# A change to a kernel

A Trainium2 kernel in Tile for eight cores. Each change is traced through the code before it is run; then its result is given, and at the end why.

## The inputs

From the reference program:

~~~python
D_MODEL = 1024
BATCH = 1
SEQ = 256
DEPTH = 1
MOBA_HEADS = 8
MOBA_HEAD_DIM = 64
MOBA_BLOCK = 256
MOBA_TOPK = 3
MOBA_Q_CHUNK = 64
DIFF_HEADS = 4
DIFF_HEAD_DIM = 64
ATTN_Q_BLOCK = 128
ROPE_THETA = 10000.0
N_GROUPS = 4
EXPERTS_PER_GROUP = 8
N_EXPERTS = N_GROUPS * EXPERTS_PER_GROUP
EXPERT_TOPK = 2
D_EXPERT = 512
NORM_EPS = 1e-6
NEG_INF = -1e30
MOBA_WIDTH = MOBA_HEADS * MOBA_HEAD_DIM
DIFF_QK_WIDTH = DIFF_HEADS * 2 * DIFF_HEAD_DIM
DIFF_V_WIDTH = DIFF_HEADS * 2 * DIFF_HEAD_DIM
_SEGMENTS = (MOBA_WIDTH, MOBA_WIDTH, MOBA_WIDTH, DIFF_QK_WIDTH, DIFF_QK_WIDTH, DIFF_V_WIDTH, D_MODEL, D_MODEL)
IN_WIDTH = sum(_SEGMENTS)
IN_SPLITS = tuple(int(s) for s in np.cumsum(_SEGMENTS)[:-1])
kernel_name = 'hybrid_moba_diffattn_hmoe_adaln'
_drawn_inputs = setup_float32
def setup_float32(seed: int = 0) -> dict:
    key = jax.random.key(0)
    ks = jax.random.split(key, 24)
    D = D_MODEL
    def nrm(k, shape, scale):
        return jax.random.normal(k, shape, jnp.float32) * scale
    return {
        'x': nrm(ks[0], (BATCH, SEQ, D), 1.0),
        'c': nrm(ks[1], (BATCH, D), 1.0),
        'w_ada': nrm(ks[2], (DEPTH, D, 6 * D), 0.5 * D ** -0.5),
        'b_ada': nrm(ks[3], (DEPTH, 6 * D), 0.02),
        'norm1_g': 1.0 + nrm(ks[4], (DEPTH, D), 0.02),
        'w_in': nrm(ks[5], (DEPTH, D, IN_WIDTH), D ** -0.5),
        'lambda_q1': nrm(ks[6], (DEPTH, DIFF_HEAD_DIM), 0.1),
        'lambda_k1': nrm(ks[7], (DEPTH, DIFF_HEAD_DIM), 0.1),
        'lambda_q2': nrm(ks[8], (DEPTH, DIFF_HEAD_DIM), 0.1),
        'lambda_k2': nrm(ks[9], (DEPTH, DIFF_HEAD_DIM), 0.1),
        'diff_subln_g': 1.0 + nrm(ks[10], (DEPTH, 2 * DIFF_HEAD_DIM), 0.02),
        'w_proj_moba': nrm(ks[11], (DEPTH, MOBA_WIDTH, D), MOBA_WIDTH ** -0.5),
        'w_proj_diff': nrm(ks[12], (DEPTH, DIFF_V_WIDTH, D), DIFF_V_WIDTH ** -0.5),
        'w_out': nrm(ks[13], (DEPTH, D, D), D ** -0.5),
        'norm2_g': 1.0 + nrm(ks[14], (DEPTH, D), 0.02),
        'w_group': nrm(ks[15], (DEPTH, D, N_GROUPS), D ** -0.5),
        'b_group': nrm(ks[16], (DEPTH, N_GROUPS), 0.01),
        'w_expert': nrm(ks[17], (DEPTH, D, N_EXPERTS), D ** -0.5),
        'b_expert': nrm(ks[18], (DEPTH, N_EXPERTS), 0.01),
        'w_gate': nrm(ks[19], (DEPTH, N_EXPERTS, D, D_EXPERT), D ** -0.5),
        'w_up': nrm(ks[20], (DEPTH, N_EXPERTS, D, D_EXPERT), D ** -0.5),
        'w_down': nrm(ks[21], (DEPTH, N_EXPERTS, D_EXPERT, D), D_EXPERT ** -0.5),
        'final_g': 1.0 + nrm(ks[22], (D,), 0.02),
    }
def setup_float32(seed=0):
    import zlib
    import numpy as np
    out = dict(_drawn_inputs(seed))
    spreads = {}
    factors = {'b_ada': 2.98,
     'norm1_g': 7.835,
     'lambda_q1': 64.0,
     'lambda_k1': 5.392,
     'lambda_q2': 4.232,
     'lambda_k2': 8.0,
     'diff_subln_g': 8.0,
     'norm2_g': 5.443,
     'b_group': 8.0,
     'b_expert': 8.0,
     'final_g': 8.065}
    for name, (base, spread) in spreads.items():
        noise = np.random.default_rng([zlib.crc32(name.encode()), seed]).standard_normal(out[name].shape)
        drawn = base * np.exp(spread * noise) if base else spread * noise
        out[name] = jnp.asarray(drawn.astype(out[name].dtype))
    for name, factor in factors.items():
        out[name] = (out[name] * factor).astype(out[name].dtype)
    return out
def setup_inputs():
    return {k: jnp.asarray(v).astype(jnp.bfloat16) for k, v in setup_float32(0).items()}
~~~

## The kernel

This version passes the check below. Parts that the changes do not touch are left out, as marked.

~~~python
import numpy as np
from concourse import mybir, bass
from concourse.masks import make_identity, make_causal_mask, make_upper_triangular
AX = ("core_a", "core_b", "hbm")
GROUPS = [list(range(8))]
f32 = mybir.dt.float32
f16 = mybir.dt.float16
bf = mybir.dt.bfloat16
ALU = mybir.AluOpType
ACTF = mybir.ActivationFunctionType
XAX = mybir.AxisListType.X
def input_shard_spec():
    return {
        "w_ada": (None, AX, None),
        "c": (None, AX),
        "w_group": (None, AX, None),
        "w_expert": (None, AX, None),
        "w_gate": (None, AX, None, None),
        "w_up": (None, AX, None, None),
        "w_down": (None, AX, None, None),
    }
def bc(ap, axis, n):
    a = ap.unsqueeze(axis)
    shape = list(a.shape)
    shape[axis] = n
    return a.broadcast_to(shape)
def rope_consts():
    inv = 1.0 / (10000.0 ** (np.arange(0, 64, 2, dtype=np.float32) / 64))
    ang = np.arange(256, dtype=np.float32)[None, :] * inv[:, None].astype(np.float32)
    cos, sin = np.cos(ang), np.sin(ang)
    return np.stack([cos, sin], 1).astype(np.float32)
def kernel(tc, ins, outs):
    nc = tc.nc
    V, A, G, PE, SP = nc.vector, nc.scalar, nc.gpsimd, nc.tensor, nc.sync
    out = outs[0]
    def mm(o, l, r, s, e):
        return nc.tensor.matmul(o, l, r, start=s, stop=e)
    def exchange(pairs, **kw):
        with tc.collective(replica_groups=GROUPS, shared_outs=[d[:] for d, _ in pairs], sems=len(pairs)) as cc:
            incs = [cc.remote_dma_broadcast_einops(d[:], s[:], remote_sem=cc.sems[i], **kw) for i, (d, s) in enumerate(pairs)]
            for i, (d, s) in enumerate(pairs):
                cc.wait_inc(cc.sems[i], incs[i], acquire=[d[:]])
    with tc.sbuf_pool(name="sbo", bufs=1) as sbo, tc.sbuf_pool(name="sb", bufs=1) as sb, tc.psum_pool(name="ps", bufs=1) as ps:
        _n = [0]
        KB = 1024
        CAP, TOP = 64, 256
        place = {
            "wp": 0, "xg": 0, "ysp0": 4 * KB,  "ysp4": 6 * KB, "ysp6": 7 * KB, "yrp0": 8 * KB, "yrp4": 10 * KB, "yrp6": 11 * KB, "hid": 12 * KB, "fs": 14 * KB,
            "wo": 16 * KB, "ye0": 16 * KB, "ye1": 18 * KB, "sg": 20 * KB, "fo": 24 * KB, "Sg": 28 * KB, "Sw": 29 * KB, "SwT": 30 * KB, "fgb": 31 * KB,
            "hh": 32 * KB, "hl": 36 * KB, "mg": 32 * KB, "x2": 34 * KB, "h2": 35 * KB, "h2h": 36 * KB, "hs0": 37 * KB, "hs1": 38 * KB,
            "ada": 40 * KB, "weu3": 40 * KB, "H0": 48 * KB, "H1": 50 * KB,
            "xs": 53 * KB, "hf": 16 * KB, "weg3": 53 * KB,
            "wi": 61 * KB, "wed3": 61 * KB,
        }
        def T(shape, dt, name):
            _n[0] += 1
            if name in place:
                return sbo.tile(shape, dt, name=f"{name}_{_n[0]}", tag=f"{name}_{_n[0]}", offset=place[name])
            return sb.tile(shape, dt, name=f"{name}_{_n[0]}", tag=f"{name}_{_n[0]}")
        def P(tag, shape, dt=f32):
            _n[0] += 1
            return ps.tile(shape, dt, name=f"p{tag}_{_n[0]}", tag=tag)
        def after(x, *ys):
            for y in ys:
                tc.add_manual_dep(x.ins, y.ins.name, mybir.DependencyInfo(mybir.DependencyClass.NoSync, mybir.DependencyReason.DATA), reason="order")
        pid = SP.partition_id()
        A.preload_act_table_set("natural_log_exp_and_others")
        eps = T([128, 1], f32, "eps")
        V.memset(eps[:], 1e-6)
        def rsqrt(o, i, scale):
            A.activation(o, i, ACTF.Ln, scale=scale, bias=eps[:])
            A.activation(o, o, ACTF.Exp, scale=-0.5)
        chain = []
        def load(o, i, back=None):
            d = SP.dma_start(out=o, in_=i)
            if back:
                if len(chain) >= back:
                    tc.add_manual_dep(d.ins, chain[-back].ins.name, mybir.DependencyInfo(mybir.DependencyClass.Sync, mybir.DependencyReason.DATA), reason="pace")
                chain.append(d)
            return d
# ... lines 81 to 93 left out
        for j0, j1 in ((0, 4), (4, 8)):
            rows = win[0, 128 * j0:128 * j1, :].rearrange("(k p) c -> p k c", p=128)
            for i, sg_ in enumerate((0, 3, 1, 4, 2)):
                load(wi[:, j0:j1, i, :], rows[:, :, bass.ds(pid * 64 + 512 * sg_, 64)])
            load(wi[:, j0:j1, 5:7, :].rearrange("p k a c -> p k (a c)"), rows[:, :, bass.ds((pid // 2) * 128 + 2560, 128)])
# ... lines 99 to 109 left out
        wrl = T([128, 36], bf, "wrl")
        fgr = T([8, 128], bf, "fgr")
        small = [(wrl[:, 0:4], ins["w_group"][0]), (wrl[:, 4:36], ins["w_expert"][0])]
        small += [(lams[:, i, :], ins[n][:, :]) for i, n in enumerate(("lambda_q1", "lambda_k1", "lambda_q2", "lambda_k2"))]
        small += [(xo[:], ins["x"][0, bass.ds(pid * 32, 32), :]), (rb[:, 0:4], ins["b_group"][:, :]), (rb[:, 4:36], ins["b_expert"][:, :])]
        small += [(fgr[:], ins["final_g"][:].rearrange("(r p) -> r p", p=128))]
        wp = T([128, 8, 1024], bf, "wp")
        for h in range(8):
            n = ("w_proj_moba", "w_proj_diff")[h // 4]
            load(wp[:, h, :], ins[n][0, 128 * (h % 4):128 * (h % 4) + 128], 4)
            load(*small[h])
        weg, weu, wed = [], [], []
        def load_gu(e):
            weg.append(T([128, 8, 512], bf, f"weg{e}"))
            weu.append(T([128, 8, 512], bf, f"weu{e}"))
            for w, n in ((weg, "w_gate"), (weu, "w_up")):
                for h in range(4):
                    load(w[e][:, 2 * h:2 * h + 2, :], ins[n][0, e, 256 * h:256 * h + 256].rearrange("(k p) c -> p k c", p=128), 4)
        def load_down(e0):
            for e in (e0, e0 + 1):
                wed.append(T([128, 4, 1024], bf, f"wed{e}"))
            for h in range(2):
                for k in range(2):
                    for e in (e0, e0 + 1):
                        if e0 and h:
                            c = slice(512 + 256 * k, 768 + 256 * k)
                            load(wed[e][:, :, c], ins["w_down"][0, e, :, c].rearrange("(k p) c -> p k c", p=128), 4)
                        else:
                            load(wed[e][:, 2 * k:2 * k + 2, 512 * h:512 * h + 512], ins["w_down"][0, e, 256 * k:256 * k + 256, 512 * h:512 * h + 512].rearrange("(k p) c -> p k c", p=128), 4)
        ident = T([128, 128], f32, "ident")
        make_identity(nc, ident[:])
        identb = T([128, 128], bf, "identb")
        G.tensor_copy(identb[:], ident[:])
        ones = T([128, 128], f32, "ones")
# ... lines 144 to 167 left out
        fsel = T([8, 2, 4, 32], bf, "fsel")
# ... lines 169 to 193 left out
        def warm(n, *prev):
            w = None
            for i in range(n):
                w2 = mm(pwm[:, 0:128], identb[:], identb[:], True, True)
                if w is None and prev:
                    after(w2, *prev)
                w = w2
            return w
        w1 = warm(14)
        def mods_part(c0, n, tag, extra=()):
            pm = P(tag, [128, n, 2])
            for j in range(n):
                last = mm(pm[:, j, :], ada[:, 128 * (c0 + j):128 * (c0 + j) + 128], chl[:], True, True)
            s = T([128, n], f32, "mods")
            red = V.tensor_reduce(s[:], pm[:], XAX, ALU.add)
            g = T([128, 8, n], f32, "modg")
            exchange([(g, s), *extra], repeat="R P F -> S P R F")
            return g, last, red
        def mods_sum(g, n, bias, prev=None):
            m = T([128, n], f32, "modm")
            mred = V.tensor_reduce(m[:], g[:].rearrange("p r c -> p c r"), XAX, ALU.add)
            if prev is not None:
                after(mred, prev)
            V.tensor_tensor(m[:], m[:], bias, ALU.add)
            return m
# ... lines 219 to 260 left out
        def values(js, prev):
            for j in js:
                wv = wi[:, j, 4:7, :].rearrange("p a c -> p (a c)")
                for i, hx in enumerate((hh, hl)):
                    s, e = (j == 0 and i == 0), (j == 7 and i == 1)
                    first = mm(V0[:], hx[:, j, 0:128], wv, s, e)
                    if j == js[0] and i == 0:
                        after(first, prev)
                    last = mm(V1[:], hx[:, j, 128:256], wv, s, e)
            return last
        wo = T([128, 8, 1024], bf, "wo")
# ... lines 272 to 279 left out
        pg = [None, None]
        def gates(j, ks, prev):
            for k in ks:
                for i, hx in enumerate((hh, hl)):
                    last = mm(pg[j][:], wgt[:, k, 128 * j:128 * j + 128], hx[:, k, :], k == 0 and i == 0, k == 7 and i == 1)
                    if k == ks[0] and i == 0:
                        after(last, prev)
            return last
# ... lines 288 to 297 left out
        tkl = V.tensor_tensor(tk[:], prot[:, 1, :], rope[:, 1, :], ALU.mult)
        V.tensor_tensor(Q[:], Q[:], tq[:], ALU.add)
        V.tensor_tensor(K[:], K[:], tk[:], ALU.add)
        pvb = P("h", [128, 41], bf)
        after(nc.tensor.transpose(pvb[:], vrb[0:41, :], identb[0:41, 0:41]), lastrot)
        wrg = T([128, 8, 36], bf, "wrg")
        mg2, ml2, mr2 = mods_part(16, 32, "e", [(wrg, wrl)])
        after(mr2, tkl)
        vl = values(range(2, 4), ml2)
        oT = []
        S_ = [P("a", [128, 384]), P("b", [128, 384])]
        for h in range(2):
            after(mm(S_[h][:], identb[:], cmask[:], True, False), vl)
        for h in range(2):
            b0 = 64 * h
            S = S_[h]
            mm(S[:, 0:128], Q[b0:b0 + 64, 0:128], K[b0:b0 + 64, 0:128], False, False)
            smm = mm(S[:, 128:384], Q[b0:b0 + 64, 128:256], K[b0:b0 + 64, :], False, True)
        vl = values(range(4, 8), smm)
        vs = [T([128, 256], f32, "vs") for _ in range(2)]
        pg[0], pg[1] = P("e", [128, 256]), P("f", [128, 256])
        gl = gates(0, range(4), vl)
        PT_ = [P("c", [128, 384]), P("d", [128, 384])]
        prs, dgs = [], []
        for h in range(2):
            S = S_[h]
# ... lines 324 to 328 left out
            sm = T([128, 2], f32, "sm")
            A.activation(pr[:, 0:128], S[:, 0:128], ACTF.Exp, bias=mx[:, 0:1], scale=0.125, accum_out=sm[:, 0:1])
            pre = A.activation(pr[:, 128:384], S[:, 128:384], ACTF.Exp, bias=mx[:, 1:2], scale=0.125, accum_out=sm[:, 1:2])
            prs.append((pr, sm, mxl, pre))
        vcb = T([128, 41], f32, "vcb")
        for a, v in ((0, V0), (1, V1)):
            cp = (A.copy, V.tensor_copy)[a]
            after(cp(vs[a][:, 0:64], v[:, 0:64]), (pre, mxl)[a])
            vsl_ = cp(vs[a][:, 64:256], v[:, 0:192])
        for h in range(2):
# ... lines 339 to 343 left out
            PT = PT_[h]
            for i in range(3):
                ptm = mm(PT[:, 128 * i:128 * i + 128], pr[:, 128 * i:128 * i + 128], dg[:, min(i, 1), :], True, True)
                if h == 0 and i == 0:
                    after(ptm, gl)
        for h in range(2):
            PT = PT_[h]
            pt = T([128, 384], f32, "pt")
            ptl = (A.copy if h else V.tensor_copy)(pt[:], PT[:])
            if h == 0:
                after(ptl, dgl)
                after(V.tensor_copy(vcb[:], pvb[:]), ptl)
            O = P("ab"[h], [128, 256])
            vsl = slice(128 * h, 128 * h + 128)
            om0 = mm(O[:, 0:128], vs[0][:, vsl], pt[:, 0:128], True, True)
            after(om0, ptm)
            mm(O[:, 128:256], vs[0][:, vsl], pt[:, 128:256], True, False)
            oml = mm(O[:, 128:256], vs[1][:, vsl], pt[:, 256:384], False, True)
            o = T([128, 8, 32], f32, "o")
            ocp = A.copy(o[:], O[:].rearrange("p (s t) -> p s t", s=8))
            oT.append(o)
        load_gu(3)
        load_down(2)
        gl = gates(0, range(4, 8), oml)
        gates(1, range(8), gl)
        m2 = mods_sum(mg2, 32, vcb[:, 0:32])
        g1, sh2, sc2, g2 = [m2[:, 8 * i:8 * i + 8] for i in range(4)]
        A2 = T([128, 8], f32, "A2")
        V.scalar_tensor_tensor(A2[:], sc2, 1.0, vcb[:, 32:40], ALU.add, ALU.mult)
        wr = T([128, 8, 36], f32, "wr")
        after(V.tensor_copy(wr[:], wrg[:]), ptl)
        rb32 = T([1, 36], f32, "rb32")
        after(V.tensor_copy(rb32[:], rb[:]), ptl)
        sh2b = T([128, 8, 32], f32, "sh2b")
        V.tensor_copy(sh2b[:], bc(sh2, 2, 32))
        pbias = P("e", [32, 36])
        mm(pbias[:], ones[0:1, 0:32], rb32[:], True, False)
        for j in range(8):
            mm(pbias[:], sh2b[:, j, :], wr[:, j, :], False, j == 7)
        biasr = T([32, 36], f32, "biasr")
        V.tensor_copy(biasr[:], pbias[:])
        gs = T([128, 8, 2, 32], f32, "gs")
        for j in range(2):
            A.activation(gs[:, :, j, :], pg[j][:].rearrange("p (s t) -> p s t", s=8), ACTF.Exp, scale=-1.0)
            V.tensor_scalar(gs[:, :, j, :], gs[:, :, j, :], 1e18, 1.0, ALU.min, ALU.add)
            A.activation(gs[:, :, j, :], gs[:, :, j, :], ACTF.Ln)
            A.activation(gs[:, :, j, :], gs[:, :, j, :], ACTF.Exp, scale=-1.0)
        gr = T([128, 8, 2, 32], f32, "gr")
        om = T([128, 8, 32], f32, "om")
        od = T([128, 8, 32], f32, "od")
        with tc.collective(replica_groups=GROUPS, shared_outs=[om[:], od[:], gr[:]], sems=3) as cx:
            i0 = cx.remote_dma_broadcast_einops(om[:], oT[0][:], remote_sem=cx.sems[0], rearrange="R P S F -> S P R F")
            i1 = cx.remote_dma_broadcast_einops(od[:], oT[1][:], remote_sem=cx.sems[1], rearrange="R P S F -> S P R F")
            i2 = cx.remote_dma_broadcast_einops(gr[:], gs[:], remote_sem=cx.sems[2], rearrange="R P S J F -> S P R J F")
            cx.wait_inc(cx.sems[0], i0, acquire=[om[:]])
            cx.wait_inc(cx.sems[1], i1, acquire=[od[:]])
            cx.wait_inc(cx.sems[2], i2, acquire=[gr[:]])
        lp = T([1, 2, 64], f32, "lp")
        after(V.tensor_tensor(lp[:], lams[:, 0::2, :], lams[:, 1::2, :], ALU.mult), ptl)
        l2 = T([1, 2], f32, "l2")
        V.tensor_reduce(l2[:], lp[:], XAX, ALU.add)
        A.activation(l2[:], l2[:], ACTF.Exp)
        nlam = T([1, 1], f32, "nlam")
        V.tensor_tensor(nlam[:], l2[:, 1:2], l2[:, 0:1], ALU.subtract)
        V.tensor_scalar(nlam[:], nlam[:], -0.2, None, ALU.add)
        pl = P("c", [128, 1])
        mm(pl[:], ones[0:1, :], nlam[:], True, True)
        nl = T([128, 1], f32, "nl")
        V.tensor_copy(nl[:], pl[:])
        sub8 = T([128, 1], f32, "sub8")
        after(V.tensor_scalar(sub8[:], vcb[:, 40:41], 0.8, None, ALU.mult), ptl)
        zero = T([128, 128], f16, "zero")
        G.memset(zero[:], 0.0)
        pxo = P("g", [128, 8, 32], bf)
        for j in range(8):
            after(nc.tensor.transpose(pxo[:, j, :], xo[:, 128 * j:128 * j + 128], identb[0:32, 0:32]), oml)
        xT = T([128, 8, 32], f32, "xT")
        after(A.copy(xT[:], pxo[:]), ocp)
        hi = T([128, 8, 32], f16, "hi")
        lo = T([128, 8, 32], f16, "lo")
        for b, r in ((0, 0), (64, 1)):
            src = om[b:b + 64, r::2, :]
            A.copy(hi[b:b + 64, 0:4, :], src)
            lom = V.tensor_tensor(lo[b:b + 64, 0:4, :], src, hi[b:b + 64, 0:4, :], ALU.subtract)
        dd = T([128, 4, 32], f32, "dd")
        V.scalar_tensor_tensor(dd[:], od[:, 1::2, :], nl[:], od[:, 0::2, :], ALU.mult, ALU.add)
        sq = T([128, 4, 32], f32, "sq")
        V.tensor_tensor(sq[:], dd[:], dd[:], ALU.mult)
        pq = P("b", [128, 128])
        mm(pq[:], ones[:], sq[:].rearrange("p a t -> p (a t)"), True, True)
        rs = T([128, 4, 32], f32, "rs")
        rsqrt(rs[:].rearrange("p a t -> p (a t)"), pq[:], 1.0 / 128)
        V.scalar_tensor_tensor(dd[:], dd[:], sub8[:], rs[:], ALU.mult, ALU.mult)
        A.copy(hi[:, 4:8, :], dd[:])
        V.tensor_tensor(lo[:, 4:8, :], dd[:], hi[:, 4:8, :], ALU.subtract)
        pp = [P("d", [128, 2, 4, 32]), P("c", [128, 2, 4, 32])]
        for br in range(2):
            for h in range(2):
                for c in range(4):
                    cb = 4 * h + c
                    for k in range(4):
                        for i, hx in enumerate((hi, lo)):
                            mm(pp[h][:, br, c, :], wp[:, 4 * br + k, 128 * cb:128 * cb + 128], hx[:, 4 * br + k, :], k == 0 and i == 0, k == 3 and i == 1)
        grv = gr[:].rearrange("p r j t -> p (r j) t").rearrange("p (b c) t -> p b c t", b=2)
        mg = T([128, 2, 8, 32], f32, "mg")
        mh = T([128, 8, 32], f16, "mh")
        ml = T([128, 8, 32], f16, "ml")
        for h in range(2):
            c = slice(4 * h, 4 * h + 4)
            for br in range(2):
                V.tensor_tensor(mg[:, br, c, :], pp[h][:, br], grv[:, br, c, :], ALU.mult)
            V.tensor_tensor(mg[:, 0, c, :], mg[:, 0, c, :], mg[:, 1, c, :], ALU.add)
            A.copy(mh[:, c, :], mg[:, 0, c, :])
            V.tensor_tensor(ml[:, c, :], mg[:, 0, c, :], mh[:, c, :], ALU.subtract)
        pz = [P("a", [128, 4, 32]), P("b", [128, 4, 32])]
        for zh in range(2):
            mm(pz[zh][:].rearrange("p c t -> p (c t)"), zero[:], identh[:], True, False)
        for kh in range(2):
            for zh in range(2):
                for c in range(4):
                    cb = 4 * zh + c
                    for k in range(4 * kh, 4 * kh + 4):
                        for i, hx in enumerate((mh, ml)):
                            mm(pz[zh][:, c, :], wo[:, k, 128 * cb:128 * cb + 128], hx[:, k, :], False, kh == 1 and c == 3 and k == 7 and i == 1)
        x2 = T([128, 8, 32], f32, "x2")
        XA = T([128, 8, 32], f32, "XA")
# ... lines 470 to 473 left out
        for zh in range(2):
            c = slice(4 * zh, 4 * zh + 4)
            V.tensor_tensor(x2[:, c], pz[zh][:], bc(g1[:, c], 2, 32), ALU.mult)
            V.tensor_tensor(x2[:, c], x2[:, c], xT[:, c], ALU.add)
            A.activation(s2[:, c], x2[:, c], ACTF.Square)
            V.tensor_tensor(XA[:, c], x2[:, c], bc(A2[:, c], 2, 32), ALU.mult)
            A.copy(XAh[:, c], XA[:, c])
            for j in range(4 * zh, 4 * zh + 4):
                mm(pr_[:], XA[:, j, :], wr[:, j, :], j == 0, j == 7)
            for j in range(4 * zh, 4 * zh + 4):
                lastp2 = mm(p2[:], s2[:, j, :], ones[:, 0:1], j == 0, j == 7)
        r2 = T([32, 1], f32, "r2")
        A.activation(r2[:], p2[:], ACTF.Ln, scale=1.0 / 1024, bias=eps[0:32])
        A.activation(r2[:], r2[:], ACTF.Exp, scale=-0.5)
        pn = P("e", [32, 1024], f16)
        for j in range(8):
            lastpn = nc.tensor.transpose(pn[:, 128 * j:128 * j + 128], XAh[:, j, :], identh[:])
            if j == 0:
                after(lastpn, lastp2)
        px2 = P("f", [128, 2, 128])
        for h in range(2):
            wx = mm(px2[:, h, :], x2[:, 4 * h:4 * h + 4, :].rearrange("p c t -> p (c t)"), ident[:], True, True)
            after(wx, lastpn)
        pwm3 = P("d", [128, 512])
        for i in range(68):
            after(mm(pwm3[:, 0:128], identb[:], identb[:], True, True), wx)
        x2n = T([128, 2, 128], f32, "x2n")
        pfg = P("h", [128, 2, 128])
        for h in range(2):
            after(mm(pfg[:, h, :], fsel[:, h].rearrange("r c t -> r (c t)"), fgr[:], True, True), wx)
        fgb = T([128, 2, 128], f32, "fgb")
        hs = [T([32, 512], f16, f"hs{i}") for i in range(2)]
        ws = T([32, 32], f16, "ws")
        lg = T([32, 36], f32, "lg")
        V.scalar_tensor_tensor(lg[:], pr_[:], r2[:], biasr[:], ALU.mult, ALU.add)
        ngm = T([32, 1], f32, "ngm")
        V.tensor_reduce(ngm[:], lg[:, 0:4], XAX, ALU.max, negate=True)
        gx = T([32, 4], f32, "gx")
        gsum = T([32, 1], f32, "gsum")
        A.activation(gx[:], lg[:, 0:4], ACTF.Exp, bias=ngm[:], accum_out=gsum[:])
        pen = T([32, 4], f32, "pen")
        V.tensor_scalar(pen[:], lg[:, 0:4], ngm[:], 0.0, ALU.add, ALU.is_lt)
        em = T([32, 32], f32, "em")
        V.scalar_tensor_tensor(em[:].rearrange("t (g e) -> t g e", g=4), bc(pen[:], 2, 8), -1e30, lg[:, 4:36].rearrange("t (g e) -> t g e", g=4), ALU.mult, ALU.add)
        m8 = T([32, 8], f32, "m8")
        V.max(m8[:], em[:])
        nm1 = T([32, 1], f32, "nm1")
        V.tensor_scalar(nm1[:], m8[:, 0:1], -1.0, None, ALU.mult)
        A.activation(hs[0][:], pn[:, 0:512], ACTF.Copy, scale=r2[:])
        ex = T([32, 32], f32, "ex")
        exi = A.activation(ex[:], em[:], ACTF.Exp, bias=nm1[:])
        after(A.activation(hs[1][:], pn[:, 512:1024], ACTF.Copy, scale=r2[:]), exi)
        esum = T([32, 1], f32, "esum")
        V.scalar_tensor_tensor(ex[:], em[:], m8[:, 1:2], ex[:], ALU.is_ge, ALU.mult, accum_out=esum[:])
        V.tensor_tensor(esum[:], esum[:], gsum[:], ALU.mult)
        V.reciprocal(esum[:], esum[:])
        wsl = V.tensor_scalar(ws[:], ex[:], esum[:], None, ALU.mult)
        after(V.tensor_copy(fgb[:], pfg[:]), wsl)
        after(A.copy(x2n[:], px2[:]), exi)
        H = [T([128, 2, 512], f16, f"H{i}") for i in range(2)]
        Wa = T([128, 2, 32], f16, "Wa")
        exchange([(H[0], hs[0]), (Wa, ws), (H[1], hs[1])], repeat="R t f -> S (R t) f", strict_dest=False)
        vpid = V.partition_id()
        mk = T([128, 2, 4], bf, "mk")
        wsel = Wa[:, :, bass.ds(vpid * 4, 4)]
        V.tensor_scalar(mk[:], wsel, 0.0, None, ALU.is_gt)
        pc = P("g", [128, 2, 4])
        mm(pc[:, 0, :], ustr[:], mk[:, 0, :], True, False)
        mm(pc[:, 0, :], ustr[:], mk[:, 1, :], False, True)
        mm(pc[:, 1, :], uinc[:], mk[:, 0, :], True, False)
        mm(pc[:, 1, :], ustr[:], mk[:, 1, :], False, True)
        ps1 = T([128, 2, 4], f32, "ps1")
        V.scalar_tensor_tensor(ps1[:], pc[:], 1.0, mk[:], ALU.add, ALU.mult)
        Sg = T([128, 2, 4, 64], f16, "Sg")
        for a in range(2):
            sgl = V.tensor_tensor(Sg[:, a], bc(iota[:], 1, 4), bc(ps1[:, a, :], 2, 64), ALU.is_equal)
        Wm = T([128, 2, 4], f32, "Wm")
        after(V.tensor_copy(Wm[:], wsel), sgl)
        xg = T([128, 8, 256], bf, "xg")
        def gather():
            for q in range(4):
                px = P("cdab"[q], [128, 2, 256])
                for j in range(2):
                    for a in range(2):
                        mm(px[:, j, :], H[q // 2][:, a, 128 * (2 * (q % 2) + j):128 * (2 * (q % 2) + j) + 128], Sg[:, a].rearrange("p e c -> p (e c)"), a == 0, a == 1)
                for j in range(2):
                    b = 2 * q + j
                    if q % 2:
                        A.activation(xg[:, b, :], px[:, j, :], ACTF.Identity, bias=sh2[:, b:b + 1])
                    else:
                        V.tensor_scalar(xg[:, b, :], px[:, j, :], sh2[:, b:b + 1], None, ALU.add)
        def spread(dst):
            for pr2 in range(2):
                pw = P("cd"[pr2], [128, 2, 128], bf)
                for a in range(2):
                    nc.tensor.transpose(pw[:, a, :], Sw[:, a, 2 * pr2:2 * pr2 + 2, :].rearrange("p e c -> p (e c)"), identb[:])
                A.copy(dst[:, pr2, :].rearrange("q (p a) -> q a p", a=2), pw[:])
        gather()
        Sw = T([128, 2, 4, 64], bf, "Sw")
        G.tensor_tensor(Sw[:], Sg[:], bc(Wm[:], 3, 64), ALU.mult)
        SwT = T([128, 2, 256], bf, "SwT")
        spread(SwT)
        ye = [T([128, 1024], bf, f"ye{i}") for i in range(2)]
        hid = T([128, 4, 4, 64], bf, "hid")
        sg = T([128, 4, 4, 64], f32, "sg")
        yT = [P(t, [128, 2, 256]) for t in "efgh"]
        parts = [(0, 4), (4, 6), (6, 8)]
        ys = [T([128, b1 - b0, 8, 32], bf, f"ysp{b0}") for b0, b1 in parts]
        yr = [T([128, 8, b1 - b0, 32], bf, f"yrp{b0}") for b0, b1 in parts]
        for z in range(4):
            mm(yT[z][:].rearrange("p j t -> p (j t)"), zerob[:, 0:128], zerob[:], True, False)
        def gate_up(e, hid, main=True):
            pgu = P("ab"[e % 2], [128, 2, 4, 64])
            for w, i in ((weg, 0), (weu, 1)):
                for f in range(4):
                    for k in range(8):
                        last = mm(pgu[:, i, f, :], w[e][:, k, 128 * f:128 * f + 128], xg[:, k, 64 * e:64 * e + 64], k == 0, k == 7)
            if main:
                silu = A.activation(sg[:, e], pgu[:, 0], ACTF.Silu)
            else:
                silu = A.activation(sg[:, e], pgu[:, 0], ACTF.Exp, scale=-1.0)
                V.tensor_scalar(sg[:, e], sg[:, e], 1.0, None, ALU.add)
                V.reciprocal(sg[:, e], sg[:, e])
                V.tensor_tensor(sg[:, e], sg[:, e], pgu[:, 0], ALU.mult)
            hm = V.tensor_tensor(hid[:, e], sg[:, e], pgu[:, 1], ALU.mult)
            return last, silu, hm
        def down(pr2, c0, c1, tag, hid, prev=None):
            py = P(tag, [128, c1 - c0])
            e = 2 * pr2
            for k in range(4):
                for q in range(2):
                    last = nc.tensor.matmul(py[64 * q:64 * q + 64, :], hid[:, e + q, k, :], wed[e + q][:, k, c0:c1], start=k == 0, stop=k == 3, tile_position=(0, 64 * q))
                    if prev is not None and k == 0:
                        after(last, prev)
            (V.tensor_copy if tag == "c" else A.copy)(ye[pr2][:, c0:c1], py[:])
            return last
        def combine(pr2, b0, b1, prev, SwT, main=True):
            for j in range(b0, b1):
                last = mm(yT[j // 2][:, j % 2, :], ye[pr2][:, 128 * j:128 * j + 128], SwT[:, pr2, :], False, main and pr2 == 1 and j % 2 == 1)
                if j == b0:
                    after(last, prev)
            return last
# ... lines 616 to 619 left out
        g2l, _, _ = gate_up(2, hid)
        combine(0, 0, 8, g2l, SwT)
        gl, silu, h3 = gate_up(3, hid)
        after(A.preload_act_table_set("natural_log_exp_and_others"), silu)
# ... lines 624 to 631 left out
        dl = down(1, 512, 768, "d", hid, dl)
        dl = combine(1, 0, 4, dl, SwT)
        dl = combine(1, 4, 6, dl, SwT)
        dl = down(1, 768, 1024, "a", hid, dl)
        lastc = combine(1, 6, 8, dl, SwT)
        ssq3 = T([128, 2], f32, "ssq3")
        junk = T([128, 128], f32, "junk")
        xg3 = T([128, 2, 128], f32, "xg3")
        r3 = T([128, 1], f32, "r3")
        fs = [T([128, 128], bf, "fsa"), T([128, 128], bf, "fsb")]
        fo = [T([128, 2, 512], bf, f"fo{i}") for i in range(2)]
        def tail(lastc, keep=False):
            for p, (b0, b1) in enumerate(parts):
                for z in range(b0 // 2, b1 // 2):
                    if z % 2 and z != 3:
                        for j in (2 * z, 2 * z + 1):
                            A.activation(ys[p][:, j - b0], yT[z][:, j % 2, :].rearrange("p (s t) -> p s t", s=8), ACTF.Copy, scale=g2[:, j:j + 1])
                    else:
                        V.tensor_tensor(ys[p][:, 2 * z - b0:2 * z - b0 + 2].rearrange("p j s t -> p j (s t)"), yT[z][:], bc(g2[:, 2 * z:2 * z + 2], 2, 256), ALU.mult)
            with tc.collective(replica_groups=GROUPS, shared_outs=[y[:] for y in yr], sems=3) as cy:
                inc = [cy.remote_dma_broadcast_einops(yr[i][:], ys[i][:], remote_sem=cy.sems[i], rearrange="R P J S F -> S P R J F") for i in range(3)]
                for i in range(3):
                    cy.wait_inc(cy.sems[i], inc[i], acquire=[yr[i][:]])
            pf = [P("b", [128, 128]), P("c", [128, 128])]
            for half in range(2):
                pfl = mm(pf[half][:], ident[:], x2n[:, half, :], True, False)
                after(pfl, lastc)
            for r in range(8):
                mm(pf[0][:], yr[0][:, r].rearrange("p j t -> p (j t)"), identb[:], False, r == 7)
            for p in (1, 2):
                for r in range(8):
                    hp = slice(64 * p - 64, 64 * p)
                    nc.tensor.matmul(pf[1][hp, :], yr[p][:, r].rearrange("p j t -> p (j t)"), identb[:], start=False, stop=r == 7, tile_position=(0, 64 * p - 64))
            p3 = P("d", [128, 1])
            for half in range(2):
                A.activation(junk[:], pf[half][:], ACTF.Square, accum_out=ssq3[:, half:half + 1])
                mm(p3[:], qsum[:].rearrange("p i t -> p (i t)"), ssq3[:, half:half + 1], half == 0, half == 1)
                V.tensor_tensor(xg3[:, half, :], pf[half][:], fgb[:, half, :], ALU.mult)
            rsqrt(r3[:], p3[:], 1.0 / 1024)
            fsl = V.tensor_scalar(fs[0][:], xg3[:, 0, :], r3[:], None, ALU.mult)
            A.activation(fs[1][:], xg3[:, 1, :], ACTF.Copy, scale=r3[:])
            with tc.collective(replica_groups=GROUPS, shared_outs=[f[:] for f in fo], sems=2) as cz:
                tot = [0] * 2
                for h in range(2):
                    for c in range(4):
                        tot[h] += cz.remote_dma_broadcast_einops(fo[h][:, :, 128 * c:128 * c + 128], fs[h][32 * c:32 * c + 32, :], remote_sem=cz.sems[h], repeat="R t f -> S (R t) f", strict_dest=False)
                for i in range(2):
                    cz.wait_inc(cz.sems[i], tot[i], acquire=[fo[i][:]])
            for i in range(2):
                (A if i % 2 else SP).dma_start(out=out[0].rearrange("(p a) d -> p a d", a=2)[:, :, 512 * i:512 * i + 512], in_=fo[i][:])
            if keep:
                for half in range(2):
                    after(V.tensor_copy(x2n[:, half, :], pf[half][:]), fsl)
        tail(lastc, True)
        cnt = nc.values_load(most[0:1, 0:1], min_val=0, max_val=256)
        psr = T([128, 2, 4], f32, "psr")
        with tc.If(cnt > CAP):
            for z in range(4):
                mm(yT[z][:].rearrange("p j t -> p (j t)"), zerob[:, 0:128], zerob[:], True, False)
            V.tensor_copy(psr[:], ps1[:])
            for r in range(CAP, TOP, CAP):
                V.tensor_scalar(psr[:], psr[:], -float(CAP), None, ALU.add)
                for a in range(2):
                    V.tensor_tensor(Sg[:, a], bc(iota[:], 1, 4), bc(psr[:, a, :], 2, 64), ALU.is_equal)
                gather()
                V.tensor_tensor(Sw[:], Sg[:], bc(Wm[:], 3, 64), ALU.mult)
                spread(SwT)
                for e in range(4):
                    gate_up(e, hid, False)
                for pr2 in range(2):
                    down(pr2, 0, 512, "c", hid)
                    dl = down(pr2, 512, 1024, "d", hid)
                    lastc = combine(pr2, 0, 8, dl, SwT, r + CAP == TOP)
            tail(lastc)
~~~

## The check

Each version is built for the chip and then run in the instruction-level simulator with its race detector on. The run must end, and the outputs must be finite and agree with the reference within bounds. A version can fail by a data race, a semaphore race, a deadlock, NaN or inf, wrong values, a read of memory that it has not written, or a refusal by the build. The simulator fills memory that was never written with NaN and refuses most reads of bytes that still belong to an earlier tile. Tile gives a tile its slot at its first write; tiles of one tag take their slots in the order in which the code first writes them, while other ready work may be reordered; a deadlock over slots is found when the kernel is built.

## Change 1, to the kernel above

~~~diff
--- before.py
+++ after.py
@@ -46,7 +46,7 @@
         CAP, TOP = 64, 256
         place = {
             "wp": 0, "xg": 0, "ysp0": 4 * KB,  "ysp4": 6 * KB, "ysp6": 7 * KB, "yrp0": 8 * KB, "yrp4": 10 * KB, "yrp6": 11 * KB, "hid": 12 * KB, "fs": 14 * KB,
-            "wo": 16 * KB, "ye0": 16 * KB, "ye1": 18 * KB, "sg": 20 * KB, "fo": 24 * KB, "Sg": 28 * KB, "Sw": 29 * KB, "SwT": 30 * KB, "fgb": 31 * KB,
+            "wo": 16 * KB, "ye0": 16 * KB, "ye1": 18 * KB, "sg": 20 * KB, "fo0": 24 * KB, "fo1": 26 * KB, "fo2": 27 * KB, "Sg": 28 * KB, "Sw": 29 * KB, "SwT": 30 * KB, "fgb": 31 * KB,
             "hh": 32 * KB, "hl": 36 * KB, "mg": 32 * KB, "x2": 34 * KB, "h2": 35 * KB, "h2h": 36 * KB, "hs0": 37 * KB, "hs1": 38 * KB,
             "ada": 40 * KB, "weu3": 40 * KB, "H0": 48 * KB, "H1": 50 * KB,
             "xs": 53 * KB, "hf": 16 * KB, "weg3": 53 * KB,
@@ -64,6 +64,7 @@
             for y in ys:
                 tc.add_manual_dep(x.ins, y.ins.name, mybir.DependencyInfo(mybir.DependencyClass.NoSync, mybir.DependencyReason.DATA), reason="order")
         pid = SP.partition_id()
+        vpid = V.partition_id()
         A.preload_act_table_set("natural_log_exp_and_others")
         eps = T([128, 1], f32, "eps")
         V.memset(eps[:], 1e-6)
@@ -366,7 +367,7 @@
         load_down(2)
         gl = gates(0, range(4, 8), oml)
         gates(1, range(8), gl)
-        m2 = mods_sum(mg2, 32, vcb[:, 0:32])
+        m2 = mods_sum(mg2, 32, vcb[:, 0:32], ptl)
         g1, sh2, sc2, g2 = [m2[:, 8 * i:8 * i + 8] for i in range(4)]
         A2 = T([128, 8], f32, "A2")
         V.scalar_tensor_tensor(A2[:], sc2, 1.0, vcb[:, 32:40], ALU.add, ALU.mult)
@@ -375,19 +376,14 @@
         rb32 = T([1, 36], f32, "rb32")
         after(V.tensor_copy(rb32[:], rb[:]), ptl)
         sh2b = T([128, 8, 32], f32, "sh2b")
-        V.tensor_copy(sh2b[:], bc(sh2, 2, 32))
-        pbias = P("e", [32, 36])
-        mm(pbias[:], ones[0:1, 0:32], rb32[:], True, False)
-        for j in range(8):
-            mm(pbias[:], sh2b[:, j, :], wr[:, j, :], False, j == 7)
+        sh2l = V.tensor_copy(sh2b[:], bc(sh2, 2, 32))
         biasr = T([32, 36], f32, "biasr")
-        V.tensor_copy(biasr[:], pbias[:])
         gs = T([128, 8, 2, 32], f32, "gs")
         for j in range(2):
-            A.activation(gs[:, :, j, :], pg[j][:].rearrange("p (s t) -> p s t", s=8), ACTF.Exp, scale=-1.0)
-            V.tensor_scalar(gs[:, :, j, :], gs[:, :, j, :], 1e18, 1.0, ALU.min, ALU.add)
+            gs1 = A.activation(gs[:, :, j, :], pg[j][:].rearrange("p (s t) -> p s t", s=8), ACTF.Exp, scale=-1.0)
+            after(V.tensor_scalar(gs[:, :, j, :], gs[:, :, j, :], 1e18, 1.0, ALU.min, ALU.add), sh2l)
             A.activation(gs[:, :, j, :], gs[:, :, j, :], ACTF.Ln)
-            A.activation(gs[:, :, j, :], gs[:, :, j, :], ACTF.Exp, scale=-1.0)
+            gsl = A.activation(gs[:, :, j, :], gs[:, :, j, :], ACTF.Exp, scale=-1.0)
         gr = T([128, 8, 2, 32], f32, "gr")
         om = T([128, 8, 32], f32, "om")
         od = T([128, 8, 32], f32, "od")
@@ -418,12 +414,13 @@
         for j in range(8):
             after(nc.tensor.transpose(pxo[:, j, :], xo[:, 128 * j:128 * j + 128], identb[0:32, 0:32]), oml)
         xT = T([128, 8, 32], f32, "xT")
-        after(A.copy(xT[:], pxo[:]), ocp)
+        xTc = A.copy(xT[:], pxo[:])
         hi = T([128, 8, 32], f16, "hi")
         lo = T([128, 8, 32], f16, "lo")
         for b, r in ((0, 0), (64, 1)):
             src = om[b:b + 64, r::2, :]
-            A.copy(hi[b:b + 64, 0:4, :], src)
+            hic = A.copy(hi[b:b + 64, 0:4, :], src)
+            after(gs1, hic)
             lom = V.tensor_tensor(lo[b:b + 64, 0:4, :], src, hi[b:b + 64, 0:4, :], ALU.subtract)
         dd = T([128, 4, 32], f32, "dd")
         V.scalar_tensor_tensor(dd[:], od[:, 1::2, :], nl[:], od[:, 0::2, :], ALU.mult, ALU.add)
@@ -434,16 +431,25 @@
         rs = T([128, 4, 32], f32, "rs")
         rsqrt(rs[:].rearrange("p a t -> p (a t)"), pq[:], 1.0 / 128)
         V.scalar_tensor_tensor(dd[:], dd[:], sub8[:], rs[:], ALU.mult, ALU.mult)
-        A.copy(hi[:, 4:8, :], dd[:])
+        hid_ = A.copy(hi[:, 4:8, :], dd[:])
+        after(xTc, hid_)
         V.tensor_tensor(lo[:, 4:8, :], dd[:], hi[:, 4:8, :], ALU.subtract)
         pp = [P("d", [128, 2, 4, 32]), P("c", [128, 2, 4, 32])]
+        pbias = P("h", [32, 36])
         for br in range(2):
             for h in range(2):
                 for c in range(4):
                     cb = 4 * h + c
                     for k in range(4):
                         for i, hx in enumerate((hi, lo)):
-                            mm(pp[h][:, br, c, :], wp[:, 4 * br + k, 128 * cb:128 * cb + 128], hx[:, 4 * br + k, :], k == 0 and i == 0, k == 3 and i == 1)
+                            ppl = mm(pp[h][:, br, c, :], wp[:, 4 * br + k, 128 * cb:128 * cb + 128], hx[:, 4 * br + k, :], k == 0 and i == 0, k == 3 and i == 1)
+                            if br == 1 and h == 0 and c == 0 and k == 0 and i == 0:
+                                after(ppl, pbl)
+            if br == 0:
+                pbl = mm(pbias[:], ones[0:1, 0:32], rb32[:], True, False)
+                after(pbl, ppl)
+                for j in range(8):
+                    pbl = mm(pbias[:], sh2b[:, j, :], wr[:, j, :], False, j == 7)
         grv = gr[:].rearrange("p r j t -> p (r j) t").rearrange("p (b c) t -> p b c t", b=2)
         mg = T([128, 2, 8, 32], f32, "mg")
         mh = T([128, 8, 32], f16, "mh")
@@ -455,6 +461,7 @@
             V.tensor_tensor(mg[:, 0, c, :], mg[:, 0, c, :], mg[:, 1, c, :], ALU.add)
             A.copy(mh[:, c, :], mg[:, 0, c, :])
             V.tensor_tensor(ml[:, c, :], mg[:, 0, c, :], mh[:, c, :], ALU.subtract)
+        V.tensor_copy(biasr[:], pbias[:])
         pz = [P("a", [128, 4, 32]), P("b", [128, 4, 32])]
         for zh in range(2):
             mm(pz[zh][:].rearrange("p c t -> p (c t)"), zero[:], identh[:], True, False)
@@ -494,13 +501,14 @@
         for h in range(2):
             wx = mm(px2[:, h, :], x2[:, 4 * h:4 * h + 4, :].rearrange("p c t -> p (c t)"), ident[:], True, True)
             after(wx, lastpn)
+        x2n = T([128, 2, 128], f32, "x2n")
+        pfg = P("h", [128, 2, 128])
+        for h in range(2):
+            fgm = mm(pfg[:, h, :], fsel[:, h].rearrange("r c t -> r (c t)"), fgr[:], True, True)
+            after(fgm, wx)
         pwm3 = P("d", [128, 512])
         for i in range(68):
-            after(mm(pwm3[:, 0:128], identb[:], identb[:], True, True), wx)
-        x2n = T([128, 2, 128], f32, "x2n")
-        pfg = P("h", [128, 2, 128])
-        for h in range(2):
-            after(mm(pfg[:, h, :], fsel[:, h].rearrange("r c t -> r (c t)"), fgr[:], True, True), wx)
+            after(mm(pwm3[:, 0:128], identb[:], identb[:], True, True), fgm)
         fgb = T([128, 2, 128], f32, "fgb")
         hs = [T([32, 512], f16, f"hs{i}") for i in range(2)]
         ws = T([32, 32], f16, "ws")
@@ -533,7 +541,6 @@
         H = [T([128, 2, 512], f16, f"H{i}") for i in range(2)]
         Wa = T([128, 2, 32], f16, "Wa")
         exchange([(H[0], hs[0]), (Wa, ws), (H[1], hs[1])], repeat="R t f -> S (R t) f", strict_dest=False)
-        vpid = V.partition_id()
         mk = T([128, 2, 4], bf, "mk")
         wsel = Wa[:, :, bass.ds(vpid * 4, 4)]
         V.tensor_scalar(mk[:], wsel, 0.0, None, ALU.is_gt)
@@ -551,17 +558,17 @@
         after(V.tensor_copy(Wm[:], wsel), sgl)
         xg = T([128, 8, 256], bf, "xg")
         def gather():
-            for q in range(4):
-                px = P("cdab"[q], [128, 2, 256])
-                for j in range(2):
+            for i, blocks in enumerate(((0, 1), (2, 3), (4, 5), (6,), (7,))):
+                px = P("cdabc"[i], [128, 2, 256])
+                for b in blocks:
                     for a in range(2):
-                        mm(px[:, j, :], H[q // 2][:, a, 128 * (2 * (q % 2) + j):128 * (2 * (q % 2) + j) + 128], Sg[:, a].rearrange("p e c -> p (e c)"), a == 0, a == 1)
-                for j in range(2):
-                    b = 2 * q + j
-                    if q % 2:
-                        A.activation(xg[:, b, :], px[:, j, :], ACTF.Identity, bias=sh2[:, b:b + 1])
-                    else:
-                        V.tensor_scalar(xg[:, b, :], px[:, j, :], sh2[:, b:b + 1], None, ALU.add)
+                        mm(px[:, b - blocks[0], :], H[b // 4][:, a, 128 * (b % 4):128 * (b % 4) + 128], Sg[:, a].rearrange("p e c -> p (e c)"), a == 0, a == 1)
+                if i % 2:
+                    for b in blocks:
+                        A.activation(xg[:, b, :], px[:, b - blocks[0], :], ACTF.Identity, bias=sh2[:, b:b + 1])
+                else:
+                    n = len(blocks)
+                    V.tensor_tensor(xg[:, blocks[0]:blocks[0] + n, :], px[:, 0:n, :], bc(sh2[:, blocks[0]:blocks[0] + n], 2, 256), ALU.add)
         def spread(dst):
             for pr2 in range(2):
                 pw = P("cd"[pr2], [128, 2, 128], bf)
@@ -639,7 +646,7 @@
         xg3 = T([128, 2, 128], f32, "xg3")
         r3 = T([128, 1], f32, "r3")
         fs = [T([128, 128], bf, "fsa"), T([128, 128], bf, "fsb")]
-        fo = [T([128, 2, 512], bf, f"fo{i}") for i in range(2)]
+        fo = [T([128, 2, 256 if i else 512], bf, f"fo{i}") for i in range(3)]
         def tail(lastc, keep=False):
             for p, (b0, b1) in enumerate(parts):
                 for z in range(b0 // 2, b1 // 2):
@@ -670,15 +677,18 @@
             rsqrt(r3[:], p3[:], 1.0 / 1024)
             fsl = V.tensor_scalar(fs[0][:], xg3[:, 0, :], r3[:], None, ALU.mult)
             A.activation(fs[1][:], xg3[:, 1, :], ACTF.Copy, scale=r3[:])
-            with tc.collective(replica_groups=GROUPS, shared_outs=[f[:] for f in fo], sems=2) as cz:
-                tot = [0] * 2
+            with tc.collective(replica_groups=GROUPS, shared_outs=[f[:] for f in fo], sems=3) as cz:
+                tot = [0] * 3
                 for h in range(2):
                     for c in range(4):
-                        tot[h] += cz.remote_dma_broadcast_einops(fo[h][:, :, 128 * c:128 * c + 128], fs[h][32 * c:32 * c + 32, :], remote_sem=cz.sems[h], repeat="R t f -> S (R t) f", strict_dest=False)
-                for i in range(2):
+                        i = h * (1 + c // 2)
+                        o = fo[i]
+                        cc0 = 128 * (c % 2 if h else c)
+                        tot[i] += cz.remote_dma_broadcast_einops(o[:, :, cc0:cc0 + 128], fs[h][32 * c:32 * c + 32, :], remote_sem=cz.sems[i], repeat="R t f -> S (R t) f", strict_dest=False)
+                for i in range(3):
                     cz.wait_inc(cz.sems[i], tot[i], acquire=[fo[i][:]])
-            for i in range(2):
-                (A if i % 2 else SP).dma_start(out=out[0].rearrange("(p a) d -> p a d", a=2)[:, :, 512 * i:512 * i + 512], in_=fo[i][:])
+            for i, (c0, c1) in enumerate(((0, 512), (512, 768), (768, 1024))):
+                (A if i % 2 else SP).dma_start(out=out[0].rearrange("(p a) d -> p a d", a=2)[:, :, c0:c1], in_=fo[i][:])
             if keep:
                 for half in range(2):
                     after(V.tensor_copy(x2n[:, half, :], pf[half][:]), fsl)
~~~

### Trace

**Step 1. The hunks in order.**
- `place`: key `"fo"` becomes `"fo0"` at 24 KB, `"fo1"` at 26 KB, `"fo2"` at 27 KB.
- `vpid = V.partition_id()` moves to the top of the kernel.
- `mods_sum(mg2, 32, ..., ptl)`: a new order edge.
- `pbias` leaves tag `e`; `sh2l`, `gs1`, `gsl` are named; the `min` after the gates' first Exp waits for `sh2l`.
- `xTc` loses its edge to `ocp`; `after(gs1, hic)` is added.
- `after(xTc, hid_)` is added; `pbias` takes tag `h`, its nine matmuls run between `br` 0 and `br` 1.
- The `biasr` copy moves behind the `mh`/`ml` loop.
- The `pfg` matmuls move ahead of the 68 warm matmuls of tag `d`.
- `gather` uses five PSUM tiles, tags `c d a b c`.
- `fo` becomes three tiles, with three semaphores and three output DMAs.

**Step 2. `fo` placement.** `T` tests `name in place`. The old key `"fo"` never matched `fo0` or `fo1`, so these tiles lived in `sb`. Now they match. `fo0` is 2·512·2 = 2048 bytes, so 24 to 26 KB; `fo1` and `fo2` are 1024 bytes each, so 26 to 27 and 27 to 28 KB.

Neighbours: `sg` is 4·4·64·4 = 4096 bytes at 20 to 24 KB, and `Sg` starts at 28 KB. The printed earlier owner of 24 to 28 KB is `wo` (16 to 32 KB), last read by the `pz` matmuls. `hf` at 16 KB has its shape in the left-out lines; it shares its range with `wo`, so its life lies apart from the tail.

Can a peer write `fo` while a core still reads `wo`? The peer's `fs` needs this core's `ys`, sent long after its `pz` matmuls, through `x2`, `H`, `xg` and `yT`. That data chain closes it.

**Step 3. The output exchange by hand.** `h=0`: `i = 0·(...) = 0` for all `c`, `cc0` = 0, 128, 256, 384. `h=1`: `c=0` gives `i=1`, `cc0=0`; `c=1` gives `i=1`, `cc0=128`; `c=2` gives `i=2`, `cc0=0`; `c=3` gives `i=2`, `cc0=128`.

So `tot[0]` counts four sends, `tot[1]` and `tot[2]` two each, and `range(3)` waits for each on its own semaphore. Columns: 512:768 come from `fo1`, 768:1024 from `fo2`, matching `(c0, c1)`. The DMA shapes are [128, 2, 512], [128, 2, 256], [128, 2, 256]. No semaphore is shared between tiles.

**Step 4. `gather`.** Old block `b = 2q+j` read `H[q//2]` at `128*(2*(q%2)+j)`; new `H[b // 4]`, `128 * (b % 4)`. At b=0: H[0], 0. At b=5: H[1], 128, and the old q=2, j=1 gives the same. At b=7: H[1], 384.

For `(6,)` only `px[:, 0, :]` is written, and the ACT read uses index 0. For `(7,)`, i=4, tag `c` again: its first write waits for VectorE's read of blocks 0 and 1, which depends on nothing later. `n=1`, so only the written half is read.

Is `V.tensor_tensor` legal with `px` in PSUM? The Trainium skill's PSUM page allows VectorE at most one tensor input from PSUM; the other, `bc(sh2[...], 2, 256)`, is SBUF. Shapes are [128, n, 256] on all three. Within a bank the second block's start clears written bits, but block one's two-matmul group is already complete. The fallback branch calls the same function with tiles that have all been written.

**Step 5. `vpid`.** It is a VectorE value, used as before in `bass.ds(vpid * 4, 4)`; defined earlier, it precedes its only printed use.

**Step 6. `pbias` in tag `h`.** The earlier printed tile of `h` is `pvb`, read by `vcb`'s copy; the next is `pfg`. At `br=0` the block after the loops defines `pbl` with `after(pbl, ppl)`. At `br=1` the first matmul names `pbl`, already bound. The operands `rb32`, `sh2b`, `wr` come from VectorE copies that need neither `pp` nor `gr`, so no cycle.

The group is start once, eight accumulates, stop at j=7, in its own bank, so `pp`'s starts do not clear its bits. `biasr` is written by the moved copy before `lg` reads it. `pfg`'s first write then waits for that copy, which has no path back from `pfg`.

**Step 7. `pfg` before the warm matmuls.** `fgm` follows `wx`; the warm matmuls follow `fgm`. `pfg` needs `fsel`, `fgr` and the release of `h`. No edge goes back from the warm ones.

**Step 8. Edges to later instructions: `xTc`.** `xTc` is traced before `hid_` and now follows it on ACT. `hid_` needs `dd`, `rs`, `pq`, `od`; none reads `xT`. `pxo` holds tag `g` longer; the next printed `g` is `pc`, after routing, which needs `x2` and hence `xT` anyway. The edge is acyclic.

**Step 9. `after(gs1, hic)`.** After the loop `gs1` is the j=1 Exp. Both `hic` copies read `om`. Does `om` need `gs`? `om` comes from `i0`, whose source is `oT[0]`, with `cx.sems[0]`. The finished `gs` is read only by `i2`, into `gr`, with `cx.sems[2]`.

Data chain: `oT` → `om` → `hic` → `gs1` → `gs` → `gr` → `mg`. No data edge returns. Across cores the same holds: every peer's `om` send reads only its own `oT`.

The open point is whether the wait on `sems[0]`, written after the send `i2`, must be queued behind it. If the three sends and waits were one unit, `gs1` would wait for itself and the build would find a cycle. The printed code gives each transfer its own semaphore and acquire, and ready work may be reordered, so the first wait can go ahead of `i2`. The Trainium skill does not say how the collective is queued. This stays a residual risk.

**Step 10. The other slots touched by the delay.** j=0 of the gates releases `e` early, for `pn`. j=1 releases `f` after `hic`; `px2` is the next printed `f` and needs `x2`, hence `gr`, hence `gs1`. No conflict.

`after(min, sh2l)`: `sh2l` needs `m2`, which needs `mg2` and, by the new edge, `ptl`. `ptl` ends as the ACT copy of `pt` and reads nothing from `m2`.

**Step 11. Weighing.** Indices, shapes, counts and PSUM groups agree. The riskiest new edge is `after(gs1, hic)`; it is closed as far as printed by `cx.wait_inc(cx.sems[0], i0, acquire=[om[:]])`, which names only `om`'s transfer. The riskiest new memory is `fo` over `wo`, closed by the exchange chain of step 2. The forecast is a pass, with a build deadlock through step 9 as the likeliest alternative.

Verdict before the run: it passes the check (chance of passing: 71 in 100).

### Result

The version deadlocked.

~~~text
concourse.bass_interp.DeadlockException: Deadlock detected!
Core 0, ins I-689, InstActivation from kernel.py::383 deadlocked waiting for instruction I-733, InstTensorCopy from kernel.py::422 to start in instruction I-689
Core 0, ins I-689, InstActivation from kernel.py::383 deadlocked waiting for instruction I-735, InstTensorCopy from kernel.py::422 to start in instruction I-689
Core 0, ins I-690, InstTensorScalarPtr from kernel.py::384 deadlocked waiting for instruction I-689, InstActivation from kernel.py::383 to complete in instruction I-690
Core 0, ins I-691, InstActivation from kernel.py::385 deadlocked waiting for instruction I-690, InstTensorScalarPtr from kernel.py::384 to complete in instruction I-691
Core 0, ins I-692, InstActivation from kernel.py::386 deadlocked waiting for instruction I-691, InstActivation from kernel.py::385 to complete in instruction I-692
Core 0, ins I-700, InstRemoteDMABroadcastHostgenTriggerAnt from kernel.py::393 deadlocked waiting for instruction I-692, InstActivation from kernel.py::386 to complete in instruction I-700
Core 0, ins I-701, InstRemoteWaitInc from kernel.py::394 deadlocked waiting for instruction I-700, InstRemoteDMABroadcastHostgenTriggerAnt from kernel.py::393 to start in instruction I-701
Core 0, ins I-702, InstRemoteWaitInc from kernel.py::395 deadlocked waiting for instruction I-701, InstRemoteWaitInc from kernel.py::394 to start in instruction I-702
Core 0, ins I-703, InstRemoteWaitInc from kernel.py::396 deadlocked waiting for instruction I-700, InstRemoteDMABroadcastHostgenTriggerAnt from kernel.py::393 to complete in instruction I-703
Core 0, ins I-703, InstRemoteWaitInc fr
~~~

## Trying a fix

Step 9 left open whether the wait on `sems[0]` queues behind `i2`; it does. I-689, the j=1 `gs1`, waits for both `hic` copies, I-733 and I-735, to start. I-690 to I-692 finish that gate, and I-700, the send `i2`, needs I-692. I-701, the declaration for `om`, needs I-700 to start. The message is cut before the copies' own lines, but they read `om`, which I-701 acquires, so `after(gs1, hic)` closes the circle. A declaration like these holds no engine, yet it keeps its written place among the collective's instructions. A repair must put the declarations for `om` and `od` ahead of `i2`. Doing it in `cx` keeps the wanted ACT order; deleting the edge would give that up.

~~~diff
--- before.py
+++ after.py
@@ -391,7 +391,7 @@
             i0 = cx.remote_dma_broadcast_einops(om[:], oT[0][:], remote_sem=cx.sems[0], rearrange="R P S F -> S P R F")
             i1 = cx.remote_dma_broadcast_einops(od[:], oT[1][:], remote_sem=cx.sems[1], rearrange="R P S F -> S P R F")
-            i2 = cx.remote_dma_broadcast_einops(gr[:], gs[:], remote_sem=cx.sems[2], rearrange="R P S J F -> S P R J F")
             cx.wait_inc(cx.sems[0], i0, acquire=[om[:]])
             cx.wait_inc(cx.sems[1], i1, acquire=[od[:]])
+            i2 = cx.remote_dma_broadcast_einops(gr[:], gs[:], remote_sem=cx.sems[2], rearrange="R P S J F -> S P R J F")
             cx.wait_inc(cx.sems[2], i2, acquire=[gr[:]])
         lp = T([1, 2, 64], f32, "lp")
~~~

The `om` declaration now needs only the `i0` and `i1` part of the collective, so both `hic` copies can start, then `gs1`, the gate and `i2`. Counts, semaphores and buffers stay the same, and no peer's `om` needs a gate. The risk is another tie between the collective's end and readers of `om`, or a second fault in the moved `fo` tiles, `pbias` or `gather` that the deadlock hid. A pass is likelier. Chance of passing: 74 in 100.

The patched version passed the check.

The pass confirms that writing `i2` behind the declarations for `om` and `od` cures the fault, with `after(gs1, hic)` and the rest of the change kept; the patched version was not run on a chip. The text before the patch says that the declarations for both `om` and `od` must go ahead of `i2`, which is too strict: the `hic` copies read only `om`, and no printed edge leads from a reader of `od` to the gates. Moving the declaration for `od` too does no harm here: `i1` is written ahead of it and needs no gate. It gives up the freedom to place the send of `gs` ahead of the declaration for `od`. The run tested the change as a whole, so it proves no single hunk alone.

## Why change 1 failed

The deciding rule is that the sends and waits of this collective are placed in written order. It comes from the message, in which the first declaration waits only for the gates' send to start. `cc.wait_inc` as called here holds no engine, so this is a cycle of placement, not of semaphore counts. The starting kernel has these lines in the same order; there no edge led from the `om` copies to the gates.

On a chip. The build stops while the instructions are being ordered, so no program exists and nothing reaches a chip.

The trace in hindsight. Step 9 went wrong. It found the right edge and stated the condition for failure, then set it aside as a residual risk with "ready work may be reordered, so the first wait can go ahead of `i2`". That assumed a freedom inside one collective which no printed line gives. Separate semaphores and acquires separate the counts, not the places in the order.

"No data edge returns" holds for data only and could not close an order edge. Step 11 repeats the error by resting the closure on what `om`'s wait names. The patched version changes only the written places of `i2` and the two waits. The recounted sends, semaphores and column ranges of step 3 and the blocks of step 4 agree with the code.

To carry over. When an edge, manual or of data, puts the producer of one send behind a reader of another buffer received in the same `tc.collective`, follow the written order of that collective's sends and waits as edges. Separate semaphores do not let an earlier-needed wait pass a send written above it.
